# A change to a kernel

A Trainium2 kernel in raw Bass. Each change is traced through the code before it is run; then its result is given, and at the end why.

## The inputs

From the reference program:

~~~python
D_MODEL = 2048
BATCH = 1
SEQ = 256
DEPTH = 1
DEC_BATCH = 8
DEC_SEQ = 1
PAST_LEN = 1024
PAGE_SIZE = 128
EPS = 1e-6
NEG_INF = -1e30
F32 = jnp.float32
POOL_WINDOWS = (2, 4, 8, 16)
POOL_GROUP = D_MODEL // 8
POOL_WIDTH = POOL_GROUP * len(POOL_WINDOWS)
POOL_HIST = max(POOL_WINDOWS) - 1
DIL_CONFIGS = ((128, 1), (512, 4), (2048, 16))
N_DIL = len(DIL_CONFIGS)
DIL_HEAD_DIM = 128
DIL_HEADS = D_MODEL // 256
DIL_WIDTH = DIL_HEADS * DIL_HEAD_DIM
DIL_BLOCK = 128
GLA_HEADS = 4
GLA_KEY_WIDTH = D_MODEL // 2
GLA_VAL_WIDTH = D_MODEL
GLA_DK = GLA_KEY_WIDTH // GLA_HEADS
GLA_DV = GLA_VAL_WIDTH // GLA_HEADS
GLA_RANK = 16
GLA_TAU = 16.0
GLA_CHUNK = 64
N_BRANCH = 3
COL_SIZES = (POOL_WIDTH,) + (DIL_WIDTH,) * (3 * N_DIL) + (GLA_KEY_WIDTH, GLA_KEY_WIDTH, GLA_VAL_WIDTH, GLA_VAL_WIDTH, GLA_RANK, N_BRANCH * D_MODEL)
N_IN = sum(COL_SIZES)
REL_BUCKETS = 32
REL_MAX_DIST = 2048
N_REL_HEADS = N_DIL * DIL_HEADS
MEM_LEN = 256
X_HEADS = 4
D_FF = 11 * D_MODEL // 4
~~~

The reference program's inputs, by name, type and shape:

~~~text
x_prompt: float32 [1, 256, 2048]
x_sample: float32 [8, 1, 2048]
state_pool: float32 [1, 8, 15, 1024]
cache_dil1_kv: float32 [1, 8, 128, 2, 8, 128]
cache_dil2_kv: float32 [1, 8, 512, 2, 8, 128]
cache_dil3_kv: float32 [1, 8, 1024, 2, 8, 128]
state_gla: float32 [1, 8, 4, 256, 512]
cache_mem_kv: float32 [1, 8, 256, 2, 4, 256]
state_ffn_conv: float32 [1, 8, 2, 11264]
mem_prompt: float32 [1, 256, 2048]
rel_bias: float32 [32, 24]
norm_mix_pre: float32 [1, 2048]
norm_mix_post: float32 [1, 2048]
w_in: float32 [1, 2048, 22544]
pool_w: float32 [1, 4, 256, 256]
pool_scale: float32 [1, 1024]
gla_w_a2: float32 [1, 16, 1024]
gla_b_a: float32 [1, 1024]
gla_norm: float32 [1, 2048]
w_br_pool: float32 [1, 1024, 2048]
w_br_dil: float32 [1, 1024, 2048]
w_br_gla: float32 [1, 2048, 2048]
w_mix_out: float32 [1, 2048, 2048]
norm_x_pre: float32 [1, 2048]
norm_x_post: float32 [1, 2048]
norm_mem: float32 [1, 2048]
w_xq: float32 [1, 2048, 1024]
w_xkv: float32 [1, 2048, 2048]
w_xo: float32 [1, 1024, 2048]
norm_ffn_pre: float32 [1, 2048]
norm_ffn_post: float32 [1, 2048]
w_up: float32 [1, 2048, 11264]
conv_w: float32 [1, 3, 11264]
conv_b: float32 [1, 11264]
w_down: float32 [1, 5632, 2048]
~~~

## The kernel

This version passes the check below. Parts that the changes do not touch are left out, as marked.

~~~python
from contextlib import ExitStack
import numpy as np
import concourse.bass as bass
from concourse import mybir
from concourse.alu_op_type import AluOpType as ALU
F32 = mybir.dt.float32
F32R = mybir.dt.float32r
ACT = mybir.ActivationFunctionType
AX = mybir.AxisListType
ds = bass.ds
P = 128
D = 2048
# ... lines 13 to 51 left out
    def at(self, name, body=0):
        return self.sem, body * self.n + (self.n + self.names.index(name) + 1)
# ... lines 54 to 73 left out
    def before(self, b, i=0):
        return self.evac[b], i * self.outs.count(b) + (self.base[b] + 1)
def build(nc, A):
    with ExitStack() as ctx:
# ... lines 78 to 85 left out
        def at(name, shape, off, dt=F32):
            return nc.alloc_sbuf_tensor_at(name, shape, dtype=dt, offset=off, align_bytes=8)
        TB = T * 4
        W_RAW, W_HI, W_LO = (region(RING * SLOT * 4) for _ in range(3))
        R_HH, R_HL = (region(KB * TB) for _ in range(2))
        R_YH, R_YL = (region(FH * TB) for _ in range(2))
        R_M = region(KB * TB)
        R_X = region(KB * TB)
        R_CONST = region(512 * 2 + 2048)
# ... lines 95 to 105 left out
        ident = at("identity", [P, P], R_CONST)
# ... lines 107 to 223 left out
        bank = [ctx.enter_context(nc.psum_tensor(f"bank{b}", [P, 512], F32)) for b in range(8)]
# ... lines 225 to 282 left out
        G_SET = steps("gpsimd_setup", "ident0 ident ones neg stat keep1 keep apart rows0")
# ... lines 284 to 295 left out
        A_GT = steps("scalar_gla_tail", " ".join(f"sd{b}_{t}" for b in range(NS) for t in range(2))
                     + " om0 om1 om2 om3 os sq root yh0 yh1 yh2 yh3")
        V_GT = steps("vector_gla_tail", "qm " + " ".join(f"sn{b}_{t}" for b in range(NS) for t in range(2))
# ... lines 299 to 311 left out
        V_PO = steps("vector_pool", "pos cinv " + " ".join(
            (f"l{g - 1} ua{g - 1} ub{g - 1} " if g else "") + " ".join(f"w{g}_{k}" for k in range(g + 1))
# ... lines 314 to 364 left out
        def x_names(names):
            return " ".join(f"{n}_{h}" for slot in X_SLOTS for w, h in slot for n in names.get(w, "").split())
# ... lines 367 to 374 left out
        xc_in = [[sem(f"mem_cache_{n}_{half}_loaded") for half in ("first", "second")] for n in "abc"]
# ... lines 376 to 393 left out
        P_Y = steps("tensor_y", "c0 c1 c2 c3 c4 " + " ".join(f"y{c}" for c in range(4)))
        A_Y = steps("scalar_y", " ".join(f"y{c} z{c}" for c in range(4)))
        V_Y = steps("vector_y", "c0 c1 c2 c3 c4 " + " ".join(f"y{c}" for c in range(4)))
# ... lines 397 to 468 left out
        def turn(out, in_, rows):
            return nc.tensor.transpose(out, in_, ident[0:rows, 0:rows])
# ... lines 471 to 490 left out
        def _(sp):
# ... lines 492 to 619 left out
            for c in range(4):
                sp.wait_ge(*V_Y.at(f"y{c}"))
# ... lines 622 to 628 left out
        def _(pool):
            for s, n in credits:
                pool.sem_inc(s, n)
            nc.gpsimd.memset(ident[:, :], 0.0).then_inc(G_SET("ident0"), 1)
            pool.wait_ge(*G_SET.at("ident0"))
            nc.gpsimd.affine_select(out=ident[:, :], in_=ident[:, :], compare_op=ALU.not_equal, fill=1.0, base=0,
                                    pattern=[[-1, P]], channel_multiplier=1).then_inc(G_SET("ident"), 1)
# ... lines 636 to 771 left out
            for kind, h, user in (("v", 2, 1), ("k", 3, 2)):
                for half in range(2):
                    pool.wait_ge(*V_X.at(f"k{4 * half + 3}_{user}"))
# ... lines 775 to 787 left out
            pool.wait_ge(*V_Y.at("c4"))
# ... lines 789 to 793 left out
        def _(act):
# ... lines 795 to 907 left out
            def gla_tail(k, h):
                if k < 5:
                    for b in TAIL_SEQS[k]:
                        act.wait_ge(ss_in[b // 2 % 3], state_count(b // 2, h))
                        for t in range(2):
                            st = pair_state(b)[:, t, :]
                            nc.scalar.activation(st, st, ACT.Copy, scale=la[:, ds(h * 2 + t, 1), NP + b])\
                                .then_inc(A_GT(f"sd{b}_{t}"), 1)
# ... lines 916 to 1171 left out
            def x_piece(w, h):
# ... lines 1173 to 1175 left out
                if w == "sc":
# ... lines 1177 to 1179 left out
                    for m in range(2):
                        nc.scalar.activation(xp[:, m, :], bank[XP_BANKS[h]][:, m * NP:(m + 1) * NP], ACT.Exp, scale=1.0 / 16,
                                             bias=xst[:, 2 + m:3 + m], accum_out=xst[:, 4 + m:5 + m])\
                            .then_inc(A_X(f"e{m}_{h}"), 1)
# ... lines 1184 to 1202 left out
                if w == "po":
# ... lines 1204 to 1206 left out
                    for c in range(4):
                        rows = slice(32 * c, 32 * c + NS)
                        copy(xom[rows, :], bank[3][rows, 0:NP]).then_inc(A_X(f"om{c}_{h}"), 1)
# ... lines 1210 to 1255 left out
                        .then_inc(A_N[1](f"hi{t}"), 1)
                if c:
                    squares(c - 1)
            squares(7)
            act.wait_ge(*V_N[1].at("var2"))
            nc.scalar.activation(rstd[:, :], rstd[:, :], ACT.Sqrt).then_inc(A_N[1]("root2"), 1)
            for half, (up, up_e, down, down_e) in enumerate(PH_FFN):
                def conv(p, S, V, j, i, n, hi_first=False):
                    kind, q = j % 2, j // 2
                    col = half * FH + kind * FT
                    if hi_first:
                        split_hi(act, p, j, i)
                    if kind:
                        act.wait_ge(*V.at(f"u{j - 1}", i))
                        g = cg[:, q, :]
                        nc.scalar.activation(g, g, ACT.Gelu_apprx_tanh).then_inc(S(f"g{q}"), 1)
                    if V is V_F[half]:
                        before = V.at(f"lo{q}", i - 1)
                    else:
                        before = V_F[half].at("lo0", 6)
                    act.wait_ge(*before)
                    act.wait_ge(*p.saved(j, i))
                    c = (cg, cv)[kind][:, q, :]
                    nc.scalar.activation(c, sqr[:, j % 3, :], ACT.Identity, scale=param(PC_CW + 176 + col, n),
                                         bias=param(PC_CB + col, n)).then_inc(S(f"c{j}"), 1)
                    copy(unew[:, ds(n + col, 1), :], sqr[:, j % 3:j % 3 + 1, NP - 2:T]).then_inc(S(f"n{j}"), 1)
                    if kind:
                        act.wait_ge(*V.at(f"m{q}", i))
                        copy(y_hi[:, ds(n, 1), :], cv[:, q:q + 1, :]).then_inc(S(f"hi{q}"), 1)
                    if not hi_first:
                        split_hi(act, p, j, i)
                for j in range(6):
                    conv(up, A_F[half], V_F[half], j, 0, j // 2, half == 0 and j < 2)
                with act.Fori(1, 7) as i:
                    for j in range(6):
                        conv(up, A_F[half], V_F[half], j, i, i * 3 + j // 2)
                for j in range(2):
                    conv(up_e, A_FE[half], V_FE[half], j, 0, 21)
                def down_tile(p, S, k, i, n):
                    for r in range(2):
                        act.wait_ge(projected, p.c(2 * k + r, i) + 1)
                        if r and half == 0:
                            copy(merged[:, ds(n, 1), :], bank[p.outs[k]][:, None, 0:T]).then_inc(evac[p.outs[k]], 1)
                        if more(p, 2 * k + r, i):
                            split_hi(act, p, 2 * k + r, i)
                        if r and half == 1:
                            act.wait_ge(*p.saved(k, i))
                            act.wait_ge(*(V_OUT["down"].at(f"acc{k}", i - 1) if S == "down" else V_OUT["down"].at("acc0", 4)))
                            nc.scalar.activation(sqr[:, k:k + 1, :], merged[:, ds(n, 1), :], ACT.Square)\
                                .then_inc(A_OUT[S](f"sq{k}"), 1)
                with act.Fori(0, 4) as i:
                    for k in range(3):
                        down_tile(down, "down", k, i, i * 3 + k)
                for k in range(3):
                    down_tile(down, "down", k, 4, 12 + k)
                down_tile(down_e, "down_end", 0, 0, 15)
            norm(2, None)
            for c in range(4):
                act.wait_ge(*P_Y.at(f"y{c}"))
                copy(ytok[:, 0, c * 512:c * 512 + 512], bank[(3, 6)[c % 2]][:, :]).then_inc(A_Y(f"y{c}"), 1)
                copy(ytok_s[:, c * 512:c * 512 + 512], bank[(5, 0)[c % 2]][0:NS, :]).then_inc(A_Y(f"z{c}"), 1)
        @block.tensor
        def _(pe):
            pe.wait_ge(*G_SET.at("ident"))
            pe.wait_ge(par_loaded, 14 * 16)
            for g, (rows, c0) in enumerate([(P, 0), (104, P), (88, 232), (88, 320), (88, 408)]):
                mm = turn(bank[7][:, c0:c0 + rows], prow[0:rows, g, :], rows)
            mm.then_inc(P_SET("par"), 1)
            pe.wait_ge(bias_loaded, 32)
            pe.wait_ge(*G_SET.at("neg"))
            for g in range(3):
                nc.tensor.matmul(bank[3 + g][0:8, 0:383], relx[:, 8 * g:8 * g + 8], onehot[:, 383 * g:383 * g + 383],
                                 start=True, stop=True).then_inc(P_SET(f"tz{g}"), 1)
            off = 3 * 383
            at0 = 0
            for g in range(3):
                nc.tensor.matmul(bank[6][0:8, at0:at0 + DSLOTS[g]], relx[:, 8 * g:8 * g + 8],
                                 onehot[:, off + at0:off + at0 + DSLOTS[g]], start=True, stop=True)
                at0 += DSLOTS[g]
            for g in range(3):
# ... lines 1336 to 1341 stand in the diff
                return product(pe, PH_GA, 0, 0, 0, [H_BLOCKS[n]], first=n == 0, fresh=n == 0, last=n == KB - 1)
            for t in range(KB):
                if t == 0:
                    pe.wait_ge(*A_SET.at("sx2"))
                    pe.wait_ge(*V_SET.at("sx1"))
                if t < 4:
                    pe.wait_ge(*V_SET.at(("tz0", "tz1", "tz2", "sb")[t]))
                else:
                    pe.wait_ge(*V_SET.at(f"lo{t - 5}" if t > 4 else "par"))
                out = bank[3 + t % 5]
                turn(out[:, 0:P], xtok[:, 0, t * P:t * P + P], P)
                turn(out[:, P:NP], xtok[:, 1, t * P:t * P + P], P)
                turn(out[:, NP:T], xtok_s[:, t * P:t * P + P], NS).then_inc(P_SET(f"x{t}"), 1)
                if t >= 5:
                    gate_block(t - 5)
            for n in range(KB - 5, KB):
                mm = gate_block(n)
            mm.then_inc(projected, 1)
            def gla_head(h, tail):
                p = PH_GLA
                for j in range(12):
                    product(pe, p, j, j, h, H_BLOCKS).then_inc(projected, 1)
                    tail(j)
                    if j == 4:
                        pe.wait_ge(*V_GLA.at("ke1_1", h))
                        for m in range(2):
                            for t in range(2):
                                mm = turn(bank[3][:, m * NP + t * P:m * NP + t * P + P], g_kh[:, t, m * P:m * P + P], P)
                        mm.then_inc(P_GLA("t_kh"), 1)
                    if j == 5:
                        pe.wait_ge(*p.saved(3, h))
                        pe.wait_ge(*A_GLA.at("o0", h - 1))
                        for m in range(2):
                            for t in range(2):
                                nc.tensor.matmul(bank[4][:, m * P:m * P + P], g_kt[:, t, m * P:m * P + P],
                                                 g_qt[:, t, m * P:m * P + P], start=t == 0, stop=t == 1)
                        for m in range(2):
                            for t in range(2):
                                c = m * P + 64
                                mm = nc.tensor.matmul(bank[4][0:64, c:c + 64], g_kx[:, t, m, :],
                                                      g_qt[:, t, c:c + 64], start=t == 0, stop=t == 1)
                        mm.then_inc(P_GLA("a"), 1)
                    if j == 8:
                        pe.wait_ge(*p.saved(7, h))
                        pe.wait_ge(*V_GLA.at("S1_1", h - 1))
                        for m in range(2):
                            for v in range(4):
                                mm = turn(bank[6 + m][:, v * P:v * P + P], g_vT[:, v, m * P:m * P + P], P)
                            mm.then_inc(P_GLA(f"t_v{m}"), 1)
                        pe.wait_ge(*V_GT.at("var", h - 1))
                        for v in range(4):
                            mm = turn(bank[5][0:NS, v * P:v * P + P], g_vT[:, v, NP:T], P)
                        mm.then_inc(P_GLA("t_vs"), 1)
                    def intra(m, name):
                        for v in range(4):
                            mm = nc.tensor.matmul(bank[4 + m][:, v * P:v * P + P], g_vtok[:, m, v * P:v * P + P],
                                                  g_at[:, m, :], start=v == 0, stop=False, skip_group_check=True)
                        mm.then_inc(P_GLA(name), 1)
                    def inter(name):
                        for v in range(4):
                            for t in range(2):
                                mm = nc.tensor.matmul(bank[5][:, v * P:v * P + P], g_S[:, t, v * P:v * P + P],
                                                      g_qt[:, t, P:NP], start=False, stop=v == 3 and t == 1,
                                                      skip_group_check=True)
                        mm.then_inc(P_GLA(name), 1)
                    def update(m, name):
                        for t in range(2):
                            mm = nc.tensor.matmul(bank[6 + t][:, :], g_khtok[:, m, t * P:t * P + P], g_vtok[:, m, :],
                                                  start=True, stop=True)
                        mm.then_inc(P_GLA(name), 1)
                    if j == 9:
                        pe.wait_ge(*V_GLA.at("vtok1", h))
                        pe.wait_ge(*G_GLA.at("mask", h))
                        intra(0, "o0a")
                        update(0, "u0")
                    if j == 10:
                        pe.wait_ge(*A_GLA.at("vs", h))
                        intra(1, "o1a")
                        pe.wait_ge(*V_GLA.at("S0_1", h))
                        inter("i1")
# ... lines 1422 to 1500 left out
            def dil_tail(k, h, last=False):
# ... lines 1502 to 1527 left out
                if k == 6:
                    pe.wait_ge(*V_DT.at("sn", h))
                    for g in range(3):
                        n = DSLOTS[g]
                        mm = nc.tensor.matmul(bank[7][0:n, NS * g:NS * g + NS], ssamp[:, g * P:g * P + n],
                                              ident[0:NS, 0:NS], start=True, stop=True)
# ... lines 1534 to 1665 left out
            def spread(h, n):
# ... lines 1667 to 1671 left out
                mm.then_inc(P_X(f"sp{n}_{h}"), 1)
            def x_piece(w, h):
# ... lines 1674 to 1702 left out
                if w in ("ka", "kb"):
                    for n in ((0, 1) if w == "ka" else (2, 3)):
                        if n < 2:
                            pe.wait_ge(*V_X.at(f"ql_{h}"))
                            if h:
                                pe.wait_ge(*V_X.at(f"k{2 * n + 5}_{h - 1}"))
                        else:
                            pe.wait_ge(*V_X.at(f"k{2 * (n - 2) + 1}_{h}"))
                        spread(h, n)
                if w == "sm":
                    pe.wait_ge(*V_X.at(("ql_0", "ql_2", "ql_2", "ql_3")[h]))
                    pe.wait_ge(*V_X.at(f"k7_{h}"))
                    if h:
                        pe.wait_ge(*A_X.at(("qt_2", "ps_1", "pt_2")[h - 1]))
                    for mt in range(2):
                        mm = turn(bank[7][0:NS, mt * P:mt * P + P], xsct[:, mt, :], P)
                    mm.then_inc(P_X(f"sct_{h}"), 1)
                if w == "ps":
                    pe.wait_ge(*V_X.at(f"sn_{h}"))
                    for mt in range(2):
                        mm = nc.tensor.matmul(bank[7][:, 256 + mt * NS:264 + mt * NS], ssx[:, mt * P:mt * P + P],
                                              ident[0:NS, 0:NS], start=True, stop=True)
                    mm.then_inc(P_X(f"ps_{h}"), 1)
                if w == "po":
                    pe.wait_ge(*A_X.at(f"ps_{h}"))
                    pe.wait_ge(*(A_X.at(("pt_1", "xo_1", "pt_3")[h - 1]) if h else V_XT.at("x12")))
                    for half in range(2):
                        pe.wait_ge(*x_loaded_cache("v", h, half))
                    for b in range(NS):
                        for mt in range(2):
                            r = 32 * (2 * (b % 2) + mt)
                            mm = nc.tensor.matmul(bank[3][r:r + NS, 0:NP], xps[:, mt, b, :], x_buffer("v", h)[:, b, mt, :],
                                                  start=b < 2, stop=b >= NS - 2)
                    mm.then_inc(P_X(f"po_{h}"), 1)
                if w == "pv":
                    pe.wait_ge(*A_X.at(f"om3_{h}"))
                    if h == 0:
                        pe.wait_ge(*V_X.at("sel"))
                    for t in range(2):
                        mm = nc.tensor.matmul(bank[3][:, 272 + t * NS:280 + t * NS], xom[:, t * P:t * P + P], xsel[:, :],
                                              start=True, stop=True)
                    mm.then_inc(P_X(f"pv_{h}"), 1)
                if w == "oo":
                    pe.wait_ge(*V_KV.at(f"t{9 + 2 * h}"))
                    pe.wait_ge(*A_X.at(f"pt_{h}"))
                    pe.wait_ge(*V_X.at(("k7_3", "k7_3", "ol_0", "ol_1")[h]))
                    for t in range(2):
                        for mt in range(2):
                            e0 = h * NP + t * P
                            mm = nc.tensor.matmul(bank[O_BANKS[h]][:, t * NP:(t + 1) * NP], kvtok2[:, mt, e0:e0 + P],
                                                  xpT[h][:, mt, :], start=mt == 0, stop=mt == 1)
                    mm.then_inc(P_X(f"o_{h}"), 1)
            def xo_part(p, j, r, i, k0, n, **how):
                return product(pe, p, j, 2 * j + r, i, over(o_hi, o_lo, n, r * P + k0 * 2 * P, k0, 2 * P), fresh=r == 0,
                               first=k0 == 0, last=k0 + n == 8, **how)
            for u, work in enumerate(X_SLOTS):
                if u < 8:
                    product(pe, PH_XQ, u, u, 0, H_BLOCKS, each=None if u else lambda n: V_N[0].at(f"lo{n}"))\
                        .then_inc(projected, 1)
                    if u < KA:
                        kv_turn(u)
                elif u - 8 < KB - KA:
                    product(pe, PH_KB, u - 8, u - 8, 0, MEM_BLOCKS, cols=NP).then_inc(projected, 1)
                    if u > 8:
                        kv_turn(u - 9 + KA)
                elif u - 8 == KB - KA:
                    kv_turn(KB - 1)
                for w, h in work:
                    x_piece(w, h)
                if u == X_EARLY:
                    for j, r in ((0, 0), (0, 1), (1, 0)):
                        xo_part(PH_XO, j, r, 0, 0, 6, each=lambda n: V_X.at(f"ols_{n // 2}"))
            def xo_slot(p, j, i):
                for r in range(2):
                    mm = xo_part(p, j, r, i, 0, 8)
                mm.then_inc(projected, 1)
            pe.wait_ge(*V_X.at("ols_3"))
            for r in range(2):
                mm = xo_part(PH_XO, 0, r, 0, 6, 2)
            mm.then_inc(projected, 1)
            xo_part(PH_XO, 1, 0, 0, 6, 2)
            xo_part(PH_XO, 1, 1, 0, 0, 8).then_inc(projected, 1)
            xo_slot(PH_XO, 2, 0)
            with pe.Fori(1, 2) as i:
                for j in range(3):
                    xo_slot(PH_XO, j, i)
            xo_slot(PH_XO_E, 0, 0)
            pe.wait_ge(hr_in, 16)
            for c in range(4):
                for r in range(4):
# ... lines 1793 to 1798 stand in the diff
                pe.wait_ge(*A_N[1].at(f"q{t}"))
                nc.tensor.matmul(bank[7][r:r + 32, 0:T], ones[:, 0:32], square(t), start=t < 4, stop=t >= KB - 4)\
                    .then_inc(P_N[1](f"s{t}"), 1)
            def up_block(j, n):
                return product(pe, PH_FFN[0][0], j, j, 0, [H_BLOCKS[n]], fresh=n == 0, first=n == 0, last=n == KB - 1)
            LAG = 10
            pe.wait_ge(*V_N[1].at("var"))
            for n in range(KB):
                pe.wait_ge(*V_N[1].at(f"lo{n}"))
                for j in range(2):
                    mm = up_block(j, n)
                    if n == KB - 1:
                        mm.then_inc(projected, 1)
                if n >= 5:
                    square_sum(n - 5)
                if n >= LAG:
                    up_block(2, n - LAG)
            for t in range(KB - 5, KB):
                square_sum(t)
            for n in range(KB - LAG, KB):
                if n == KB - LAG + 2:
                    pe.wait_ge(*V_N[1].at("four"))
                    nc.tensor.matmul(bank[7][:, 0:T], ones[:, :], acc[:, :], start=True, stop=True).then_inc(P_N[1]("all"), 1)
                mm = up_block(2, n)
            mm.then_inc(projected, 1)
            for half, (up, up_e, down, down_e) in enumerate(PH_FFN):
                for j in range(0 if half else 3, 6):
                    product(pe, up, j, j, 0, H_BLOCKS).then_inc(projected, 1)
                with pe.Fori(1, 7) as i:
                    for j in range(6):
                        product(pe, up, j, j, i, H_BLOCKS).then_inc(projected, 1)
                for j in range(2):
                    product(pe, up_e, j, j, 0, H_BLOCKS).then_inc(projected, 1)
                def down_slot(p, k, r, i):
                    product(pe, p, 2 * k + r, k, i, over(y_hi, y_lo, FH // 2, 0, r * FH // 2), first=r == 0,
                            last=r == 1).then_inc(projected, 1)
                pe.wait_ge(*V_F[half].at("lo2", 6))
                for k in range(3):
                    for r in range(2):
                        if k == 0 and r == 1:
                            pe.wait_ge(*V_FE[half].at("lo0"))
                        down_slot(down, k, r, 0)
                with pe.Fori(1, 5) as i:
                    for k in range(3):
                        for r in range(2):
                            down_slot(down, k, r, i)
                if half == 1:
                    for c in range(5):
                        for r in range(2):
                            mm = turn(bank[3 + c][0:2 * FT, r * P:r * P + P], unew[:, :, 2 * c + r], P)
# ... lines 1849 to 1855 stand in the diff
                if c >= 2:
                    pe.wait_ge(*A_Y.at(f"z{c - 2}"))
                    pe.wait_ge(*V_Y.at(f"y{c - 2}"))
                else:
                    pe.wait_ge(*V_Y.at("c4"))
                    pe.wait_ge(*V_N[2].at("var"))
                for t in range(4):
                    for m in range(2):
                        turn(bank[(a, b)[m]][:, t * P:t * P + P], xres[:, 4 * c + t, m * P:m * P + P], P)
                    mm = turn(bank[z][0:NS, t * P:t * P + P], xres[:, 4 * c + t, NP:T], P)
                mm.then_inc(P_Y(f"y{c}"), 1)
        @block.vector
        def _(dve):
            dve.wait_ge(x_loaded, 48)
            dve.wait_ge(*G_SET.at("stat"))
            nc.vector.tensor_tensor_reduce(out=junk[1][:, :], in0=xtok[:, 1, :], in1=xtok[:, 1, :], scale=1.0, scalar=0.0,
                                           op0=ALU.mult, op1=ALU.add, accum_out=stat[:, 1:2]).then_inc(V_SET("sq1"), 1)
            dve.wait_ge(*V_SET.at("sq1"))
            dve.wait_ge(*A_SET.at("sq2"))
            nc.vector.tensor_scalar(stat[:, 3:6], stat[:, 0:3], 1.0 / D, EPS, ALU.mult, ALU.add).then_inc(V_SET("var"), 1)
            dve.wait_ge(*A_SET.at("root"))
            nc.vector.reciprocal(stat[:, 9:12], stat[:, 6:9]).then_inc(V_SET("rstd"), 1)
            dve.wait_ge(*V_SET.at("rstd"))
            nc.vector.tensor_scalar(xtok[:, 1, :], xtok[:, 1, :], stat[:, 10:11], None, ALU.mult).then_inc(V_SET("sx1"), 1)
            dve.wait_ge(*P_SET.at("par"))
            nc.vector.tensor_copy(par[:, 0:PC_END], bank[7][:, 0:PC_END]).then_inc(V_SET("par"), 1)
            for g in range(3):
                dve.wait_ge(*P_SET.at(f"tz{g}"))
                nc.vector.tensor_copy(toep[:, g, 0:383], bank[3 + g][0:8, 0:383]).then_inc(V_SET(f"tz{g}"), 1)
            dve.wait_ge(*P_SET.at("sb"))
            nc.vector.tensor_copy(sbias_all[:, 0:SSEEN + 3], bank[6][0:8, 0:SSEEN + 3]).then_inc(V_SET("sb"), 1)
            def first_lo(c):
                for n, half in enumerate(HALVES):
                    dve.wait_ge(hi_ready, 2 * c + 1 + n)
                    nc.vector.tensor_tensor(w_lo[:, c, half], raw[:, c, half], w_hi[:, c, half].bitcast(F32),
                                            ALU.subtract).then_inc(lo_ready, 1)
            for t in range(KB):
                dve.wait_ge(*A_SET.at(f"hi{t}"))
                nc.vector.scalar_tensor_tensor(out=h_lo[:, t, :], in0=bank[3 + t % 5][:, 0:T],
                                               scalar=param(PC_MIXPRE, t), in1=h_hi[:, t, :].bitcast(F32),
                                               op0=ALU.mult, op1=ALU.subtract).then_inc(V_SET(f"lo{t}"), 1)
                if t in (0, 9):
                    first_lo(t // 9)
            first_lo(2)
            dve.wait_ge(*G_SET.at("ident"))
            nc.vector.tensor_reduce(g_sel[:, :], ident[:, :].rearrange("p (c r) -> p r c", r=32)[:, 0:NS, :], AX.X, ALU.add)\
                .then_inc(V_SET("sel"), 1)
            split_lo(dve, PH_GA, 0)
            for t in range(8):
                dve.wait_ge(*P_PRE.at(f"z{t}"))
                nc.vector.tensor_scalar(la[:, t, :], bank[3 + t % 4][:, 0:T], param(PC_BA, t), None, ALU.add)\
                    .then_inc(V_PRE(f"z{t}"), 1)
            def log_decay(n):
                z = la[:, DEC[n], :]
                dve.wait_ge(*A_PRE.at(f"ln{n}"))
                nc.vector.scalar_tensor_tensor(out=z, in0=z, scalar=0.0, in1=gtmp[:, DEC[n], :],
                                               op0=ALU.min, op1=ALU.subtract).then_inc(V_PRE(f"min{n}"), 1)
                dve.wait_ge(*V_PRE.at(f"min{n}"))
                nc.vector.tensor_scalar(z, z, 1.0 / 16, None, ALU.mult).then_inc(V_PRE(f"scale{n}"), 1)
                dve.wait_ge(*V_PRE.at(f"scale{n}"))
                for t in range(DEC[n].start, DEC[n].stop):
                    nc.vector.tensor_tensor_scan(la[:, t, 0:NP], scan_keep[:, :], la[:, t, 0:NP], 0.0,
                                                 ALU.mult, ALU.add).then_inc(V_PRE(f"scan{t}"), 1)
            def later_heads(j):
                if j == 6:
                    log_decay(1)
            dve.wait_ge(*G_SET.at("keep"))
            log_decay(0)
            def gla_head(h, tail):
                p = PH_GLA
                for j in range(12):
                    ps = bank[p.outs[j]]
                    dve.wait_ge(projected, p.c(j, h) + 1)
                    if j == 0:
                        dve.wait_ge(*A_GLA.at("dec", h))
                    if j < 2:
                        nc.vector.tensor_scalar(g_qs[:, ds(h * 2 + j, 1), :], ps[:, None, NP:T], 1.0 / 16, None,
                                                ALU.mult).then_inc(V_GLA(f"qs{j}"), 1)
                        nc.vector.scalar_tensor_tensor(out=g_qt[:, j, :], in0=ps[:, 0:NP], scalar=1.0 / 16,
                                                       in1=g_qt[:, j, :], op0=ALU.mult, op1=ALU.mult)\
                            .then_inc(evac[p.outs[j]], 1)
                    elif j < 4:
# ... lines 1938 to 1945 left out
                        for m in range(2):
                            nc.vector.tensor_scalar(kh_in_chunks[:, m, 0, :], g_kx[:, t, m, :],
                                                    g_dec[:, t, 2 * m + 1:2 * m + 2], None, ALU.mult)\
                                .then_inc(V_GLA(f"ke{t}_{m}"), 1)
# ... lines 1950 to 1983 left out
            def gla_tail(k, h):
# ... lines 1985 to 1989 left out
                if k < 5:
                    for b in TAIL_SEQS[k]:
                        dve.wait_ge(vb_in[b // 2 % 2], h * 32 + (b // 4 * 16 + 16))
                        dve.wait_ge(*A_GT.at(f"sd{b}_1", h))
                        for t in range(2):
                            st = pair_state(b)[:, t, :]
                            nc.vector.scalar_tensor_tensor(out=st, in0=g_vb[:, b % 4, :],
                                                           scalar=g_ks[:, ds(h * 2 + t, 1), b], in1=st,
                                                           op0=ALU.mult, op1=ALU.add).then_inc(V_GT(f"sn{b}_{t}"), 1)
# ... lines 1999 to 2084 left out
            def dil_tail(k, h):
# ... lines 2086 to 2107 left out
                if k == 5:
# ... lines 2109 to 2127 left out
                    for g in range(3):
                        nc.vector.tensor_scalar(pdiag[:, g, :], ident[0:NS, 0:NS], ssamp[:, SSEEN + g:SSEEN + g + 1],
# ... lines 2130 to 2137 left out
            nc.vector.tensor_reduce(dsel[:, :], ident[:, :].rearrange("p (c r) -> p r c", r=32)[:, 0:NS, :], AX.X, ALU.add)\
# ... lines 2139 to 2209 left out
            for j in range(8):
# ... lines 2211 to 2220 left out
                for k in range(g + 1):
                    if k:
                        dve.wait_ge(*V_PO.at(f"w{g}_{k - 1}"))
                    first, by = (2 << k) - 1, 1 << k
                    nc.vector.tensor_tensor(wsum[k % 2][:, :, first:UW], src[:, :, first:UW],
                                            src[:, :, first - by:UW - by], ALU.add).then_inc(V_PO(f"w{g}_{k}"), 1)
                    src = wsum[k % 2]
                dve.wait_ge(*V_PO.at(f"w{g}_{g}"))
# ... lines 2229 to 2289 left out
            def y_rows(c):
                dve.wait_ge(*P_Y.at(f"y{c}"))
                nc.vector.tensor_copy(ytok[:, 1, c * 512:c * 512 + 512], bank[(4, 7)[c % 2]][:, :]).then_inc(V_Y(f"y{c}"), 1)
# ... lines 2293 to 2342 left out
            nc.vector.tensor_reduce(xsel[:, :], ident[:, :].rearrange("p (c r) -> p r c", r=32)[:, 0:NS, :], AX.X, ALU.add)\
                .then_inc(V_X("sel"), 1)
            nc.vector.tensor_copy(xhot[:, :], ident[0:NS, 0:NS]).then_inc(V_X("hot"), 1)
# ... lines 2346 to 2351 left out
            def x_piece(w, h):
# ... lines 2353 to 2356 left out
                if w == "sc":
# ... lines 2358 to 2365 left out
                    for m in range(2):
                        nc.vector.tensor_scalar(xp[:, m, :], xp[:, m, :], xst[:, 6 + m:7 + m], None, ALU.mult)\
                            .then_inc(V_X(f"n{m}_{h}"), 1)
# ... lines 2369 to 2374 left out
                if w in ("ka", "kb"):
                    for n in ((0, 1) if w == "ka" else (2, 3)):
                        dve.wait_ge(*P_X.at(f"sp{n}_{h}"))
                        for k in range(2):
# ... lines 2379 to 2383 left out
                            ins.then_inc(V_X(f"k{b}_{h}"), 1)
# ... lines 2385 to 2466 left out
            for half, (up, up_e, down, down_e) in enumerate(PH_FFN):
# ... lines 2468 to 2528 left out
                if half == 1:
                    for c in range(5):
                        dve.wait_ge(*P_Y.at(f"c{c}"))
                        nc.vector.tensor_copy(newtok[:, 2 * c:2 * c + 2, :],
                                              bank[3 + c][0:2 * FT, 0:NP].rearrange("p (r e) -> p r e", e=P))\
                            .then_inc(V_Y(f"c{c}"), 1)
# ... lines 2535 to 2564 left out
def kernel(**inputs):
# ... lines 2566 to 2577 left out
    return tuple(r.results[0][f"out_{name}"] for name, _ in _OUTS)
~~~

## The check

Each version is built for the chip and then run in the instruction-level simulator with its race detector on. The run must end, and the outputs must be finite and agree with the reference within bounds. A version can fail by a data race, a semaphore race, a deadlock, NaN or inf, wrong values, a read of memory that it has not written, or a refusal by the build. The simulator fills memory that was never written with NaN and refuses most reads of bytes that still belong to an earlier tile.

## Change 1, to the kernel above

~~~diff
--- before.py
+++ after.py
@@ -1336,6 +1336,9 @@
                 mm = nc.tensor.matmul(bank[6][0:8, SSEEN + g:SSEEN + g + 1], relx[:, 8 * g:8 * g + 8],
                                       onehot[:, off + SSEEN + g:off + SSEEN + g + 1], start=True, stop=True)
             mm.then_inc(P_SET("sb"), 1)
+            def keep_busy(n, b=7):
+                for _ in range(n):
+                    nc.tensor.matmul(bank[b][:, 0:P], ident[:, :], ident[:, :], start=True, stop=True)
             H_BLOCKS = over(h_hi, h_lo)
             def gate_block(n):
                 pe.wait_ge(*V_SET.at(f"lo{n}"))
@@ -1793,6 +1796,7 @@
                     mm = turn(bank[3 + c][:, r * 2 * FT:(r + 1) * 2 * FT], hrows[:, 4 * c + r, :], 2 * FT)
                 mm.then_inc(P_H(f"h{c}"), 1)
             xo_slot(PH_XO_E, 1, 0)
+            keep_busy(7)
             norm(1, V_OUT["xo_end"].at("acc3"))
             def square_sum(t):
                 r = 32 * (t % 4)
@@ -1849,7 +1853,10 @@
                         mm.then_inc(P_Y(f"c{c}"), 1)
                 for r in range(2):
                     down_slot(down_e, 0, r, 0)
+            pe.wait_ge(*V_Y.at("c4"))
+            keep_busy(6)
             norm(2, V_OUT["down_end"].at("acc0"))
+            keep_busy(25, 3)
             for c in range(4):
                 pe.wait_ge(*V_N[2].at(f"x{4 * c + 3}"))
                 a, b, z = ((3, 4, 5), (6, 7, 0))[c % 2]
~~~

### Trace

1. Hunk 1 defines `keep_busy(n, b=7)` in the tensor program: n matmuls into `bank[b][:, 0:P]`, both operands `ident[:, :]`, start and stop true, no increment. Hunk 2 calls `keep_busy(7)` (bank 7) between `xo_slot(PH_XO_E, 1, 0)` and `norm(1, ...)`. Hunk 3 adds a wait on `V_Y.at("c4")`, then `keep_busy(6)` (bank 7) before `norm(2, ...)` and `keep_busy(25, 3)` (bank 3) after it.

2. Operands. `ident` is F32 [128, 128] in SBUF, so the output is [128, 128] fp32, 512 bytes per partition inside a 2 KiB bank. The fp32 form already stands in `nc.tensor.matmul(bank[7][0:n, NS * g:NS * g + NS], ssamp..., ident[0:NS, 0:NS], ...)`. Is `ident` written before the read? The tensor program opens with `pe.wait_ge(*G_SET.at("ident"))`. Is it still intact late? `turn` multiplies by it in the final y loop, after every added call, so its bytes must survive until then.

3. Call one, bank 7. Who may still read bank 7? Late in cross attention the sample scores go there: `sct_3` is turned into `bank[7][0:NS, ...]`, and the "ps" piece waits `V_X.at("sn_3")`. The "ps" output in columns 256 to 271 is drained by Scalar; "po" waits `A_X.at("ps_3")`. If spread or `O_BANKS` use bank 7, "oo" waits on `k7_3` for head 0 already, and `pe.wait_ge(*V_X.at("ols_3"))` follows every slot. All these precede `keep_busy(7)` on the tensor queue.

4. Could `PH_XO_E` itself put its output in bank 7, still being drained? Its `outs` are left out. The h turns use `bank[3 + c]`, c = 0 to 3, hence banks 3 to 6, just ahead of its last tile. No printed line places that output in 7, and the later code takes bank 7 for the norm sums. The question remains a small unseen risk.

5. After call one, `norm(1, ...)` and `square_sum` write bank 7. Does leftover data leak? `square_sum` has `start=t < 4` with r = 0, 32, 64, 96, so each quadrant begins fresh; t = 4 to 15 accumulate, and t = 15 stops at r = 96. The "all" product has `start=True`. On the Trainium skill's PSUM page, a first_mm matmul clears the written bits over the bank and its quadrants and overwrites, and matmuls start and complete in program order. The busy matmuls therefore land before those sums, and no group of bank 7 is open when they run.

6. Call two. In half 1 the turns fill `bank[3 + c]` for c = 0 to 4, so bank 7 holds c4 while Vector copies it to `newtok`. Is that copy ordered? The new wait `V_Y.at("c4")` stands ahead of `keep_busy(6)`, and Vector increments c4 upon completion of that very copy. Steps before y0 in `V_Y` are c0 to c4, so later y increments cannot satisfy it early.

7. Can the new wait hang? Vector's c4 needs `P_Y` c4, issued earlier on the tensor queue. If Vector handles the last down tile first, both `down_slot(down_e, 0, r, 0)` calls are also issued before the wait. The old code waits for the same count at c = 0. Nothing issued after the wait feeds it in the printed lines.

8. Call three, after `norm(2, ...)`. The norm result is read by Vector for "var", possibly from bank 7. Writing bank 7 here would meet that read; the call passes b = 3. Bank 3's earlier reader is the c0 copy, ordered by c4 on the same Vector sequence. The next reader is Scalar's `copy(ytok[:, 0, ...], bank[(3, 6)[c % 2]])`, behind `P_Y` y0, whose turns follow the 25 matmuls and overwrite columns 0 to 511. Does down_e drain from bank 3? Its product is issued with no printed wait after c0's turn into bank 3, and `norm(2, V_OUT["down_end"].at("acc0"))` names the drain of its last tile in any case.

9. No semaphore is incremented by the busy matmuls, so counts such as `projected` are unchanged. `keep_busy` is defined in the tensor function before all three calls.

10. Forecast: a pass. The riskiest new access is `keep_busy(6)` on bank 7 beside Vector's c4 copy, closed by `pe.wait_ge(*V_Y.at("c4"))`. The residue is the left-out bank choice of the last projection tiles, which could only bring a bank conflict.

Verdict before the run: it passes the check (chance of passing: 89 in 100).

### Result

The version passed the check.

## Why change 1 passed

A near version failed with a data race:

~~~text
PsumBankConflict: PSUM bank conflict (core 0): PE WRITE(bank7) and the earlier DVE READ(bank7) both use PSUM bank 7, partitions 0-31, and nothing orders them: the earlier instruction is DVE instruction #2411 and engine PE is only synchronized with DVE instructions through #2404.
Prior Instruction I-22610 : DVE TensorCopy wait:S[tensor_y]>=14 out=[dt.float32@conv_new_rows_197_set+1024:[[1280, 88], [1, 256]]] in=[dt.float32@bank7_set:[[512, 88], [1, 256]]]  update:S[vector_y]++1
[cut]
~~~

From that version to this one:

~~~diff
--- before.py
+++ after.py
@@ -1854,7 +1854,7 @@
                 for r in range(2):
                     down_slot(down_e, 0, r, 0)
+            pe.wait_ge(*V_Y.at("c4"))
             keep_busy(6)
             norm(2, V_OUT["down_end"].at("acc0"))
-            pe.wait_ge(*V_Y.at("c4"))
             keep_busy(25, 3)
             for c in range(4):
~~~

The place that could break most easily is `keep_busy(6)`, which writes `bank[7][:, 0:P]`. In half 1, bank 7 also takes the c = 4 turns (`bank[3 + c]`), and Vector copies `bank[3 + c][0:2 * FT, 0:NP]` into `newtok`. In this version `pe.wait_ge(*V_Y.at("c4"))` stands directly before `keep_busy(6)`, and that copy raises the c4 count on completion.

The near version had the same wait after `norm(2, ...)`. Its message names PE WRITE(bank7) against DVE #2411, a TensorCopy of 88 partitions by 256 columns that waits for `tensor_y` >= 14. `P_Y` has nine names, so c4 is 9 + 4 + 1 = 14: this is the c4 copy. PE was synchronized only through #2404. The message gives no id for the PE write. The lines that differ only move that wait from behind `keep_busy(6)` and `norm(2, ...)` to ahead of them, and the kernel before the change passed with `norm(2, ...)` ahead of its c4 wait, so the write is one of the `keep_busy(6)` matmuls.

The deciding rule comes from the message and agrees with the Trainium skill's PSUM page: two engines must not use one bank in the same quadrant unordered. `keep_busy(25, 3)` follows the wait too, so the c0 copy out of bank 3 is covered. The first call, into bank 7 before `norm(1, ...)`, rests partly on left-out lines.

On a chip. No chip run of this version is shown, and a pass in the simulator leaves that open.

The trace in hindsight. The forecast was right. Step 6 decided it: it named the c4 copy out of bank 7, which is the copy in the near version's message, and the new wait ahead of `keep_busy(6)`. Step 7's no-hang argument holds in the run. Step 4 left open whether the last projection tile uses bank 7, since the `outs` are left out; the pass settles that the checker found no conflict there. Step 3's claim that Scalar drains the "ps" output, step 5's that `norm(1, ...)` writes bank 7, and step 8's account of where the `norm(2, ...)` result is read, also rested on left-out lines.

To carry over. When filler matmuls are added to a PSUM bank, find the last copy out of that bank by another engine and check that the wait for it stands before the first filler, not merely before the next real use.
